# A change to a kernel

A Trainium2 kernel in Tile. Each change is traced through the code before it is run; then its result is given, and at the end why.

## The inputs

From the reference program:

~~~python
D_MODEL = 1024
BATCH = 1
SEQ = 512
DEPTH = 1
POOL_WINDOWS = (2, 4, 8, 16)
POOL_GROUPS = len(POOL_WINDOWS)
POOL_WIDTH = D_MODEL
POOL_GROUP = POOL_WIDTH // POOL_GROUPS
SGU_CHUNK = 128
SGU_WIDTH = D_MODEL
SGU_HEADS = 8
SGU_HEAD_DIM = SGU_WIDTH // SGU_HEADS
N_BRANCHES = 2
IN_WIDTH = POOL_WIDTH + 2 * SGU_WIDTH + N_BRANCHES * D_MODEL
D_FF = 2816
CONV_WIDTH = 3
PLE_DIM = 256
EPS = 1e-6
kernel_name = "hybrid_pool_sgu_convffn_ple"
_drawn_inputs = setup_inputs
def setup_inputs(seed: int = 0) -> dict:
    key = jax.random.key(seed)
    ks = jax.random.split(key, 24)
    f32 = jnp.float32
    L, D = DEPTH, D_MODEL
    def nrm(k, shape, scale):
        return jax.random.normal(k, shape, f32) * scale
    def gain(k, shape):
        return 1.0 + 0.05 * jax.random.normal(k, shape, f32)
    return {
        "x": nrm(ks[0], (BATCH, SEQ, D), 1.0),
        "p": nrm(ks[1], (DEPTH, BATCH, SEQ, PLE_DIM), 1.0),
        "mix_norm": gain(ks[2], (L, D)),
        "w_in": nrm(ks[3], (L, D, IN_WIDTH), D ** -0.5),
        "w_pool": nrm(ks[4], (L, POOL_GROUPS, POOL_GROUP, POOL_GROUP), POOL_GROUP ** -0.5),
        "pool_scale": gain(ks[5], (L, POOL_WIDTH)),
        "sgu_norm": gain(ks[6], (L, SGU_WIDTH)),
        "w_spatial": nrm(ks[7], (L, SGU_HEADS, SGU_CHUNK, SGU_CHUNK), 0.5 * SGU_CHUNK ** -0.5),
        "b_spatial": gain(ks[8], (L, SGU_HEADS, SGU_CHUNK)),
        "w_branch_a": nrm(ks[9], (L, POOL_WIDTH, D), POOL_WIDTH ** -0.5),
        "w_branch_b": nrm(ks[10], (L, SGU_WIDTH, D), SGU_WIDTH ** -0.5),
        "w_out": nrm(ks[11], (L, D, D), D ** -0.5),
        "ffn_norm": gain(ks[12], (L, D)),
        "w_up": nrm(ks[13], (L, D, 2 * D_FF), D ** -0.5),
        "conv_w": nrm(ks[14], (L, CONV_WIDTH, 2 * D_FF), CONV_WIDTH ** -0.5),
        "conv_b": nrm(ks[15], (L, 2 * D_FF), 0.02),
        "w_down": nrm(ks[16], (L, D_FF, D), D_FF ** -0.5),
        "ple_norm": gain(ks[17], (L, D)),
        "w_ple_gate": nrm(ks[18], (L, D, D), D ** -0.5),
        "w_ple": nrm(ks[19], (L, PLE_DIM, D), PLE_DIM ** -0.5),
        "final_norm": gain(ks[20], (D,)),
    }
def setup_inputs(seed=0):
    import zlib
    import numpy as np
    out = dict(_drawn_inputs(seed))
    spreads = {}
    factors = {'sgu_norm': 22.593,
     'b_spatial': 3.796,
     'conv_b': 4.319,
     'ple_norm': 74.622,
     'pool_scale': 4.297,
     'ffn_norm': 3.277}
    for name, (base, spread) in spreads.items():
        noise = np.random.default_rng([zlib.crc32(name.encode()), seed]).standard_normal(out[name].shape)
        drawn = base * np.exp(spread * noise) if base else spread * noise
        out[name] = __import__('jax').numpy.asarray(drawn.astype(out[name].dtype))
    for name, factor in factors.items():
        out[name] = (out[name] * factor).astype(out[name].dtype)
    return out
~~~

## The kernel

This version passes the check below. Lines that stand in the diff are not repeated here, as marked.

~~~python
from contextlib import ExitStack
import concourse.bass as bass
import concourse.tile as tile
from concourse import mybir
from concourse.masks import make_identity
F32 = mybir.dt.float32
F32R = mybir.dt.float32r
AF = mybir.ActivationFunctionType
ALU = mybir.AluOpType
PSUM = bass.MemoryType.PSUM
P = 128
T = 512
H = T // 2
D = 1024
KD = D // P
NT = T // P
FF = 2816
KF = FF // P
HEADS = 8
WINDOWS = (2, 4, 8, 16)
PAD = 16
EPS = 1e-6
# ... lines 23 to 123 stand in the diff
        if scale is None:
            S.copy(b[:, 0, :], src)
            V.tensor_tensor(b[:, 1, :], src, b[:, 0, :].bitcast(F32), op=ALU.subtract)
        else:
# ... lines 128 to 133 stand in the diff
        return pr[:, c + i:c + i + 1]
    ones = const.tile([P, P], F32, name="ones")
    V.memset(ones, 1.0)
    ones_r = const.tile([P, P], F32R, name="ones_r")
    S.copy(ones_r, ones)
    wake = pst.tile([P, P], F32, tag="st", name="wake")
    for _ in range(WAKE):
        PE.matmul(wake, ones, ones, start=True, stop=True)
    ident = const.tile([P, P], F32, name="ident")
    make_identity(nc, ident)
    neghalf = const.tile([P, NT], F32, name="neghalf")
    V.memset(neghalf, -0.5)
    edge = const.tile([P, len(WINDOWS), PAD], F32, name="edge")
    for gi, w in enumerate(WINDOWS):
        for t in range(w - 1):
            G.memset(edge[:, gi, t:t + 1], float(w) / float(t + 1))
    def rstd_of(ss):
        ms = small.tile([P, NT], F32, tag="ms", name="ms")
        V.tensor_scalar(ms, ss, 1.0 / D, EPS, op0=ALU.mult, op1=ALU.add)
        r = small.tile([P, NT], F32, tag="rt", name="rt")
        G.tensor_tensor(r, ms, neghalf, op=ALU.pow)
        return r
    class Norm:
        def __init__(self):
            self.acc = None
        def add(self, x):
            if self.acc is None:
                self.acc = tmp.tile([P, T], F32, tag="acc", name="acc", bufs=2)
                S.activation(self.acc, x, AF.Square)
            else:
                sq = work("sq")
                S.activation(sq, x, AF.Square)
                V.tensor_tensor(self.acc, self.acc, sq, op=ALU.add)
        def token(self):
            ss = pst.tile([P, NT], F32, tag="st", name="ss")
            for b in range(NT):
                PE.matmul(ss[:, b:b + 1], self.acc[:, b * P:(b + 1) * P], ones[:, 0:1], start=True, stop=True)
# ... lines 171 to 327 stand in the diff
        S.activation(cc, z, AF.Identity, scale=col(C_CW, 3 * i + 2), bias=col(C_CB, i))
        V.scalar_tensor_tensor(cc[:, 1:], z[:, :T - 1], col(C_CW, 3 * i + 1), cc[:, 1:],
                               op0=ALU.mult, op1=ALU.add)
        V.scalar_tensor_tensor(cc[:, 2:], z[:, :T - 2], col(C_CW, 3 * i), cc[:, 2:],
                               op0=ALU.mult, op1=ALU.add)
        return cc
    h = []
    for i in range(KF):
        a = conv(2 * i)
        S.activation(a, a, AF.Gelu)
        b = conv(2 * i + 1)
        V.tensor_tensor(a, a, b, op=ALU.mult)
        h.append(split(a))
# ... lines 341 to 420 stand in the diff
    a = {k: np.asarray(v) for k, v in i.items()}
# ... lines 422 to 427 stand in the diff
    up = ft(a["w_up"][0])
    cw, cb = a["conv_w"][0], a["conv_b"][0]
    def pairs(z):
        return np.stack([z[:KF], z[KF:]], 1).reshape(z.shape)
    cwt = pairs(cw.T.reshape(2 * KF, P, 3)).transpose(1, 0, 2).reshape(P, -1)
    cbt = pairs(cb.reshape(2 * KF, P)).T
    par = np.concatenate([cols(a["mix_norm"][0]), cols(a["pool_scale"][0]), cols(a["sgu_norm"][0]),
                          cols(a["ffn_norm"][0]), cols(a["ple_norm"][0]), cwt, cbt], 1)
    o = {
        "xT": a["x"][0].T.reshape(KD, P, T),
        "pT": a["p"][0, 0].T.reshape(2, P, T),
# ... lines 439 to 457 stand in the diff
    return {k: np.ascontiguousarray(o[k]) for k in _ORDER}
def kernel(**inputs):
    import concourse.bacc as bacc
    from concourse.bass_utils import run_bass_kernel_spmd
    arrays = _layout(inputs)
    nc = bacc.Bacc("TRN2", target_bir_lowering=False, num_devices=1)
    args = [nc.dram_tensor(f"in_{n}", arrays[n].shape, F32, kind="ExternalInput").ap() for n in _ORDER]
    out = nc.dram_tensor("out", (NT, P, D), F32, kind="ExternalOutput").ap()
    with tile.TileContext(nc) as tc, ExitStack() as ctx:
        trunk(ctx, tc, *args, out)
    r = run_bass_kernel_spmd(nc, [{f"in_{n}": arrays[n] for n in _ORDER}], core_ids=[0])
    return r.results[0]["out"].reshape(1, T, D)
~~~

## The check

Each version is built for the chip and then run in the instruction-level simulator with its race detector on. The run must end, and the outputs must be finite and agree with the reference within bounds. A version can fail by a data race, a semaphore race, a deadlock, NaN or inf, wrong values, a read of memory that it has not written, or a refusal by the build. The simulator fills memory that was never written with NaN and refuses most reads of bytes that still belong to an earlier tile. Tile gives a tile its slot at its first write; tiles of one tag take their slots in the order in which the code first writes them, while other ready work may be reordered; a deadlock over slots is found when the kernel is built. The race detector takes semaphore waits and drains, with what follows from them, as order. Queue order serves between TensorE's matmuls and transposes, except in the row-tile case below; on another engine it does not order a compute instruction's write after an earlier compute instruction's read, whatever the distance. It also counts as data races, when nothing orders them, two engines on one PSUM bank and 32-partition quadrant, reads included; two matmuls from different row tiles of one tiling mode into one bank and quadrant; and two Pool instructions in which different Q7 cores both read or both write the same 16 partitions, the cores being counted from each operand's start partition. A wait on an engine's compute instruction covers its earlier compute instructions. Most reads of SBUF or PSUM bytes last written under another tensor's name are refused, padding included.

## Change 1, to the kernel above

~~~diff
--- before.py
+++ after.py
@@ -23,101 +23,126 @@
 CW = 1024
 AHEAD = 2
 WAKE = 9
+NBLK = 37
+WB = 4
+HK = KD // 2
+LOADS = 4
 C_MIX, C_POOL, C_SGU, C_FFN, C_PLE = (8 * i for i in range(5))
 C_CW = 40
 C_CB = C_CW + 3 * 2 * KF
 NPAR = C_CB + 2 * KF
-def trunk(ctx, tc, xT, pT, wsT, par, bsp, w_p0, w_p1, w_v, w_u, w_ga, w_gb, w_pl,
+def trunk(ctx, tc, xT, pT, wsT, par, bsp, w_u0, w_u1, w_v, w_ga, w_gb, w_p, w_pl,
           w_a, w_b, w_o, w_up, w_dn, w_g, w_ple, gfin, out):
     nc = tc.nc
     const = ctx.enter_context(tc.tile_pool(name="const", bufs=1))
-    wp = ctx.enter_context(tc.tile_pool(name="wp", bufs=3))
-    xp = ctx.enter_context(tc.tile_pool(name="xp", bufs=8))
-    xgp = ctx.enter_context(tc.tile_pool(name="xgp", bufs=8))
-    blk = ctx.enter_context(tc.tile_pool(name="blk", bufs=22))
+    wp = ctx.enter_context(tc.tile_pool(name="wp", bufs=WB))
+    blk = ctx.enter_context(tc.tile_pool(name="blk", bufs=NBLK))
     tmp = ctx.enter_context(tc.tile_pool(name="tmp", bufs=1))
     small = ctx.enter_context(tc.tile_pool(name="small", bufs=2))
-    ps = ctx.enter_context(tc.tile_pool(name="ps", bufs=7, space=PSUM))
     pst = ctx.enter_context(tc.tile_pool(name="pst", bufs=1, space=PSUM))
+    ps = ctx.enter_context(tc.tile_pool(name="ps", bufs=5, space=PSUM))
+    psb = ctx.enter_context(tc.tile_pool(name="psb", bufs=1, space=PSUM))
     V, S, G, PE = nc.vector, nc.scalar, nc.gpsimd, nc.tensor
-    def chunk(src, cols=CW, keep=False, first=False):
-        raw = wp.tile([P, CW], F32, tag="raw", name="raw", bufs=3)
-        pool, th, tl = (blk, "blk", "blk") if keep else (wp, "hi", "lo")
-        hi = pool.tile([P, CW], F32R, tag=th, name="whi")
-        lo = pool.tile([P, CW], F32R, tag=tl, name="wlo")
-        nc.sync.dma_start(raw[:, :cols], src)
+    def block(name, shape=(2, T), dtype=F32):
+        return blk.tile([P, *shape], dtype, tag="blk", name=name)
+    def parts(raw, cols=CW, first=False):
+        hi = wp.tile([P, CW], F32R, tag="hi", name="whi")
+        lo = wp.tile([P, CW], F32R, tag="lo", name="wlo")
         (V.tensor_copy if first else S.copy)(hi[:, :cols], raw[:, :cols])
         V.tensor_tensor(lo[:, :cols], raw[:, :cols], hi[:, :cols].bitcast(F32), op=ALU.subtract)
         return hi, lo
     todo = []
+    loaded = []
     ready = []
+    def load_raw(src):
+        raw = block("raw", (CW,))
+        n = src.shape[-1]
+        nc.sync.dma_start(raw[:, :n], src)
+        return raw
     def plan(src, cols=CW, **kw):
-        todo.append((src, cols, kw))
-    def take(ahead=AHEAD):
-        while todo and len(ready) <= ahead:
-            src, cols, kw = todo.pop(0)
-            ready.append(chunk(src, cols, **kw))
+        got = []
+        todo.append((lambda: got.append(load_raw(src)), lambda: parts(got[0], cols, **kw)))
+    def plan_seven(w):
+        raw = {}
+        def unit(need, dst, kk, add=None):
+            def load():
+                if need:
+                    raw[need, kk] = load_raw(w["abdc".index(need), kk])
+            def cut():
+                t = raw[dst, kk]
+                if add:
+                    V.tensor_tensor(t, t, raw[add, kk], op=ALU.add)
+                return parts(t)
+            todo.append((load, cut))
+        for need, dst, add in (("a", "a", None), ("b", "a", "b"), ("c", "a", "c"), (None, "b", "c"),
+                               ("d", "a", "d"), (None, "d", None), (None, "c", None)):
+            for kk in range(2):
+                unit(need, dst, kk, add)
+    def prepare(loads=LOADS):
+        while todo and len(loaded) < loads:
+            load, cut = todo.pop(0)
+            load()
+            loaded.append(cut)
+        ready.append(loaded.pop(0)())
+    def take(ahead=AHEAD, loads=LOADS):
+        while (todo or loaded) and len(ready) <= ahead:
+            prepare(loads)
         return ready.pop(0)
+    flat = "p k f -> p (k f)"
     for k in range(KD):
-        plan(w_p0[k], 4 * P, first=k > 0)
-    flat = "p k f -> p (k f)"
+        plan(w_u0[k], 4 * P, first=k > 0)
     for f in range(KD - 4):
-        plan(w_p1[f].rearrange(flat))
-    for fh in range(2):
-        for kp in range(KD // 2):
-            plan(w_v[fh, kp].rearrange(flat))
-    for g2 in range(2):
+        plan(w_u1[f].rearrange(flat))
+    plan_seven(w_v)
+    plan_seven(w_ga)
+    plan_seven(w_gb)
+    def plan_map(g2):
         plan(w_pl[g2].rearrange("p g k d -> p (g k d)"))
-    for f in range(KD):
-        plan(w_ga[f].rearrange(flat))
-        plan(w_a[f].rearrange(flat))
-    for f in range(KD):
-        plan(w_u[f].rearrange(flat))
-    for f in range(KD):
-        plan(w_gb[f].rearrange(flat))
-        plan(w_b[f].rearrange(flat))
+    for i in range(KD):
+        plan(w_p[i].rearrange(flat))
+        plan(w_b[i // 4, i % 4].rearrange(flat))
+        if i in (4, 7):
+            plan_map(i // 5)
+    for i in range(KD):
+        plan(w_a[i // 4, i % 4].rearrange(flat))
     for f in range(KD):
         plan(w_o[f].rearrange(flat))
     for i in range(2 * KF):
         plan(w_up[i].rearrange(flat))
     DK = [(k0, min(8, KF - k0)) for k0 in range(0, KF, 8)]
-    for f in range(KD):
+    ORDER = [f for k in range(HK) for f in (k, HK + k)]
+    def plan_down(f, k0, n):
+        plan(w_dn[f, :, k0:k0 + n, :].rearrange(flat), n * P)
+    for f in ORDER[:-2]:
         for k0, n in DK:
-            plan(w_dn[f, :, k0:k0 + n, :].rearrange(flat), n * P)
+            plan_down(f, k0, n)
+    for k0, n in DK:
+        for f in ORDER[-2:]:
+            plan_down(f, k0, n)
     for k in range(2):
         plan(w_ple[k])
-    for k in range(KD):
-        plan(w_g[k], keep=True)
-    def mm3(o, w, a, first, last):
+    plan_seven(w_g)
+    def mm3(o, w, a, first, last, **kw):
         (wh, wl), (ah, al) = w, a
-        PE.matmul(o, wh, ah, start=first, stop=False)
-        PE.matmul(o, wh, al, start=False, stop=False)
-        PE.matmul(o, wl, ah, start=False, stop=last)
+        PE.matmul(o, wh, ah, start=first, stop=False, **kw)
+        PE.matmul(o, wh, al, start=False, stop=False, **kw)
+        PE.matmul(o, wl, ah, start=False, stop=last, **kw)
     def wslice(c, j, n=P):
         return c[0][:, j * n:(j + 1) * n], c[1][:, j * n:(j + 1) * n]
     def act(b, sl=slice(None)):
         return b[:, 0, sl], b[:, 1, sl]
     def work(name):
         return tmp.tile([P, T], F32, tag="work", name=name, bufs=8)
-    def padded(name):
-        t = tmp.tile([P, PAD + T], F32, tag="pad", name=name, bufs=4)
-        G.memset(t[:, :PAD], 0.0)
-        return t
     def bank():
         return ps.tile([P, T], F32, tag="mm", name="mm")
-    def project(chunks, acts):
-        o = bank()
-        n = len(acts)
-        k = 0
-        for c, m in chunks:
-            for j in range(m):
-                mm3(o, wslice(c, j), act(acts[k]), k == 0, k == n - 1)
-                k += 1
+    def proj8(acts, o=None):
+        o = bank() if o is None else o
+        c = take()
+        for k in range(KD):
+            mm3(o, wslice(c, k), act(acts[k]), k == 0, k == KD - 1)
         return o
-    def proj8(acts):
-        return project([(take(), KD)], acts)
     def split(src, scale=None):
-        b = blk.tile([P, 2, T], F32R, tag="blk", name="blk")
+        b = block("blk", (2, T), F32R)
         split_into(b, src, scale)
         return b
     def split_into(b, src, scale=None):
@@ -128,6 +153,8 @@
             S.activation(b[:, 0, :], src, AF.Copy, scale=scale)
             V.scalar_tensor_tensor(b[:, 1, :], src, scale, b[:, 0, :].bitcast(F32),
                                    op0=ALU.mult, op1=ALU.subtract)
+    def later(t, src):
+        V.tensor_copy(t, src)
     pr = const.tile([P, NPAR], F32, name="pr")
     nc.scalar.dma_start(pr[:, :KD], par[:, :KD])
     def col(c, i):
@@ -171,157 +198,275 @@
             return rstd_of(ss)
         def row(self, r):
             rb = pst.tile([P, T], F32, tag="st", name="rb")
-            dh = tmp.tile([P, PAD + T], F32R, tag="pad", name="dh", bufs=4)
-            dl = tmp.tile([P, PAD + T], F32R, tag="pad", name="dl", bufs=4)
+            dh, dl = (tmp.tile([P, T], F32R, tag="work", name=n, bufs=8) for n in ("dh", "dl"))
             for b in range(NT):
                 c = slice(b * P, (b + 1) * P)
                 V.tensor_scalar_mul(dh[:, c], ident, r[:, b:b + 1])
                 V.scalar_tensor_tensor(dl[:, c], ident, r[:, b:b + 1], dh[:, c].bitcast(F32),
                                        op0=ALU.mult, op1=ALU.subtract)
-            PE.matmul(rb, ones_r, dh[:, :T], start=True, stop=False)
-            PE.matmul(rb, ones_r, dl[:, :T], start=False, stop=True)
-            return rb
-        def row_sb(self, r):
-            rb = self.row(r)
+            PE.matmul(rb, ones_r, dh, start=True, stop=False)
+            PE.matmul(rb, ones_r, dl, start=False, stop=True)
             R = tmp.tile([P, T], F32, tag="R", name="R")
             S.copy(R, rb)
             return R
+    seeded = [psb.tile([P, T], F32, tag=f"sd{n}", name="sd") for n in range(2)]
+    def combine(k, s1, s2, E):
+        d = work("d").rearrange("p (a t) -> p a t", a=2)
+        e = work("e").rearrange("p (a t) -> p a t", a=2)
+        E.tensor_tensor(d[:, 0], s1[:, H:], s2[:, H:], op=ALU.subtract)
+        E.tensor_tensor(d[:, 1], d[:, 0], s1[:, :H], op=ALU.subtract)
+        E.tensor_tensor(e[:, 0], s1[:, :H], s1[:, H:], op=ALU.subtract)
+        E.tensor_tensor(e[:, 1], s2[:, :H], d[:, 1], op=ALU.add)
+        o = []
+        for src in (d, e):
+            t = block("cmb", (2, 2, H), F32R)
+            S.copy(t[:, :, 0], src)
+            V.tensor_tensor(t[:, :, 1], src, t[:, :, 0].bitcast(F32), op=ALU.subtract)
+            o.append(t)
+        return o
+    class Operand:
+        def __init__(self, whole, cmb):
+            self.whole, self.cmb = whole, cmb
+        def get(self, c, k, j):
+            if c in ("A11", "A12", "A22"):
+                t, c0 = self.whole[k + (HK if c[2] == "2" else 0)], H if c[1] == "2" else 0
+            else:
+                i = ("D", "S2", "S3", "E").index(c)
+                t, c0 = self.cmb[k][i // 2][:, i % 2], 0
+            return act(t, slice(c0 + j * P, c0 + (j + 1) * P))
+    def seven(op, drain, fill=(), tail=False):
+        fill = list(fill)
+        def product(o, c, first=False):
+            for kk in range(2):
+                w = take()
+                for j in range(2):
+                    for k2 in range(2):
+                        k = 2 * kk + k2
+                        mm3(o[j], op.get(c, k, j), wslice(w, k2, T), first and k == 0, k == HK - 1, skip_group_check=True)
+                if fill:
+                    fill.pop(0)()
+        a, c = [bank() for _ in range(2)], [None] * 2
+        product(a, "A11", first=True)
+        for j in range(2):
+            S.copy(seeded[j], a[j])
+        c = [bank() for _ in range(2)]
+        product(c, "D", first=True)
+        product(seeded, "S2")
+        u = [[work("u") for _ in range(2)] for _ in range(2)]
+        for j in range(2):
+            S.copy(u[0][j], seeded[j])
+        product(seeded, "S3")
+        for j in range(2):
+            S.copy(u[1][j], seeded[j])
+        for j in range(2):
+            V.tensor_tensor(u[1][j], c[j], u[1][j], op=ALU.subtract)
+            drain(1, j, 1, u[1][j], 0)
+        product(seeded, "A22")
+        for j in range(2):
+            drain(1, j, 0, seeded[j], 0)
+        product(a, "A12")
+        for j in range(2):
+            drain(0, j, 0, a[j], 0)
+        if not tail:
+            product(c, "E")
+            for j in range(2):
+                V.tensor_tensor(u[0][j], c[j], u[0][j], op=ALU.subtract)
+                drain(0, j, 1, u[0][j], 0)
+        else:
+            ws = [take() for _ in range(2)]
+            for j, c0, n in ((0, 0, T), (1, 0, H), (1, H, H)):
+                sl = slice(c0, c0 + n)
+                for k in range(HK):
+                    w = [z[:, sl] for z in wslice(ws[k // 2], k % 2, T)]
+                    mm3(c[j][:, sl], op.get("E", k, j), w, False, k == HK - 1, skip_group_check=True)
+                V.tensor_tensor(u[0][j][:, sl], c[j][:, sl], u[0][j][:, sl], op=ALU.subtract)
+                drain(0, j, 1, u[0][j][:, sl], c0)
+        for f in fill:
+            f()
+    def by_token(acts, fh, banks, kps, between=None):
+        for kp in kps:
+            c = take()
+            for b in range(NT):
+                for kk in range(2):
+                    k = 2 * kp + kk
+                    mm3(banks[b], act(acts[k], slice(b * P, (b + 1) * P)), wslice(c, kk, T), k == 0, k == KD - 1)
+    x2 = []
     x = []
     xg = []
     nm = Norm()
-    pool_o = [bank() for _ in range(4)]
+    uo = [bank() for _ in range(4)]
     def load(k):
-        xt = xp.tile([P, T], F32, tag="x", name="x")
-        nc.sync.dma_start(xt, xT[k])
-        x.append(xt)
-    src, cols, kw = todo.pop(0)
-    ready.append(chunk(src, cols, **kw))
+        if k % 2 == 0:
+            x2.append(block("x"))
+        x.append(x2[-1][:, k % 2])
+        nc.sync.dma_start(x[k], xT[k])
+    prepare(1)
     load(0)
     for k in range(KD):
         if k + 1 < KD:
             load(k + 1)
-        xt = x[k]
-        b = xgp.tile([P, 2, T], F32R, tag="xg", name="xg")
-        split_into(b, xt, col(C_MIX, k))
-        c = take(1)
+        b = split(x[k], col(C_MIX, k))
+        c = take(1, 1)
         for f in range(4):
-            mm3(pool_o[f], wslice(c, f), act(b), k == 0, k == KD - 1)
+            mm3(uo[f], wslice(c, f), act(b), k == 0, k == KD - 1)
         if k:
             nm.add(x[k - 1])
         xg.append(b)
     nm.add(x[KD - 1])
     nc.scalar.dma_start(pr[:, KD:], par[:, KD:])
     r_tok = nm.token()
-    pool_o.append(proj8(xg))
-    R = nm.row_sb(r_tok)
-    pool_o.append(proj8(xg))
-    wsm = blk.tile([P, HEADS, P], F32, tag="blk", name="wsm")
-    V.tensor_copy(wsm[:, 0, :1], x[KD - 1][:, :1])
-    nc.scalar.dma_start(wsm, wsT)
-    G.affine_select(wsm, wsm, pattern=[[0, HEADS], [1, P]], compare_op=ALU.is_ge, fill=0.0,
-                    base=0, channel_multiplier=-1)
-    bB = blk.tile([P, HEADS, P], F32, tag="blk", name="bB")
-    V.tensor_copy(bB[:, 0, :1], x[KD - 1][:, :1])
-    nc.scalar.dma_start(bB, bsp.rearrange("(o h) t -> o h t", o=1).to_broadcast([P, HEADS, P]))
-    pooled = []
+    uo.append(proj8(xg))
+    R = nm.row(r_tok)
+    uo.append(proj8(xg, seeded[0]))
+    uo.append(proj8(xg, seeded[1]))
+    uu = [block("u") for _ in range(KD // 2)]
+    cmb = []
+    def half(z, f):
+        return z[f // 2][:, f % 2]
     for f in range(KD):
-        o = pool_o[f] if f < len(pool_o) else proj8(xg)
-        z = padded("z")
-        V.tensor_tensor(z[:, PAD:], o, R, op=ALU.mult)
-        gi = f // 2
-        w = WINDOWS[gi]
-        cur, d = z, 1
-        while d < w:
-            nxt = padded("win")
-            V.tensor_tensor(nxt[:, PAD:], cur[:, PAD:], cur[:, PAD - d:PAD + T - d], op=ALU.add)
-            cur, d = nxt, 2 * d
-        V.tensor_tensor(cur[:, PAD:PAD + w - 1], cur[:, PAD:PAD + w - 1], edge[:, gi, :w - 1], op=ALU.mult)
-        pd = work("pd")
-        V.scalar_tensor_tensor(pd, cur[:, PAD:], 1.0 / w, z[:, PAD:], op0=ALU.mult, op1=ALU.subtract)
-        pooled.append(split(pd))
-    vt = [blk.tile([P, D], F32, tag="blk", name="vt") for _ in range(NT)]
+        o = uo[f] if f < len(uo) else proj8(xg)
+        u = half(uu, f)
+        V.tensor_tensor(u, o, R, op=ALU.mult)
+        S.activation(u, u, AF.Gelu)
+        if f % 2:
+            k = f // 2
+            s = []
+            for i in (k, HK + k):
+                s.append(work("sx"))
+                S.activation(s[-1], x[i], AF.Copy, scale=col(C_MIX, i))
+            cmb.append(combine(k, *s, V))
+    X = Operand(xg, cmb)
+    vt = [block("vt") for _ in range(NT)]
     vss = small.tile([P, 2, NT], F32, tag="vss", name="vss")
-    for fh in range(2):
-        os_ = [bank() for _ in range(NT)]
-        for kp in range(KD // 2):
-            c = take()
-            for b in range(NT):
-                for kk in range(2):
-                    k = 2 * kp + kk
-                    mm3(os_[b], act(xg[k], slice(b * P, (b + 1) * P)), wslice(c, kk, T), k == 0, k == KD - 1)
-        for b in range(NT):
-            vv = vt[b][:, fh * T:(fh + 1) * T]
-            S.activation(vv, os_[b], AF.Gelu, scale=r_tok[:, b:b + 1])
-            sq = work("sqv")
-            S.activation(sq, vv, AF.Square, accum_out=vss[:, fh, b:b + 1])
+    def drain_v(th, j, fh, src, c0):
+        b = 2 * th + j
+        S.activation(vt[b][:, fh], src, AF.Gelu, scale=r_tok[:, b:b + 1])
+        sq = work("sqv")
+        S.activation(sq, vt[b][:, fh], AF.Square, accum_out=vss[:, fh, b:b + 1])
+    seven(X, drain_v)
     vs = small.tile([P, NT], F32, tag="vs", name="vs")
     V.tensor_tensor(vs, vss[:, 0, :], vss[:, 1, :], op=ALU.add)
     rv = rstd_of(vs)
     for b in range(NT):
         V.tensor_scalar_mul(vt[b], vt[b], rv[:, b:b + 1])
+    wsm = block("wsm", (HEADS, P))
+    bB = block("bB", (HEADS, P))
+    for t, src in ((wsm, wsT), (bB, bsp.rearrange("(o h) t -> o h t", o=1).to_broadcast([P, HEADS, P]))):
+        later(t[:, 0, :1], uu[-1][:, 1, :1])
+        nc.scalar.dma_start(t, src)
+    G.affine_select(wsm, wsm, pattern=[[0, HEADS], [1, P]], compare_op=ALU.is_ge, fill=0.0,
+                    base=0, channel_multiplier=-1)
+    def head(f):
+        mx = bank()
+        for n in range(NT):
+            PE.matmul(mx[:, n * P:(n + 1) * P], vt[n].rearrange("p a t -> p (a t)")[:, f * P:(f + 1) * P], wsm[:, f, :],
+                      start=True, stop=True)
+        t_ = work("mx")
+        bb = bB[:, f:f + 1, :].to_broadcast([P, NT, P])
+        by_chunk = "p (n t) -> p n t"
+        V.scalar_tensor_tensor(t_.rearrange(by_chunk, n=NT), mx.rearrange(by_chunk, n=NT), col(C_SGU, f), bb,
+                               op0=ALU.mult, op1=ALU.add)
+        u = half(uu, f)
+        V.tensor_tensor(u, u, t_, op=ALU.mult)
+    def gate(op, fill=()):
+        g = [None] * NT
+        def drain(th, j, fh, src, c0):
+            b = 2 * th + j
+            if g[b] is None:
+                g[b] = block("sg")
+            S.activation(g[b][:, fh], src, AF.Sigmoid, scale=r_tok[:, b:b + 1])
+        seven(op, drain, fill)
+        return g
+    def nothing():
+        pass
+    ga = gate(X, [nothing] * 3 + [(lambda f=f: head(f)) for f in range(HEADS)])
+    gb = gate(X)
+    def pool(f):
+        o = proj8(xg)
+        z = work("z")
+        V.tensor_tensor(z, o, R, op=ALU.mult)
+        gi = f // 2
+        w = WINDOWS[gi]
+        cur, d = z, 1
+        while d < w:
+            nxt = work("win")
+            G.tensor_copy(nxt[:, :d], cur[:, :d])
+            V.tensor_tensor(nxt[:, d:], cur[:, d:], cur[:, :T - d], op=ALU.add)
+            cur, d = nxt, 2 * d
+        V.tensor_tensor(cur[:, :w - 1], cur[:, :w - 1], edge[:, gi, :w - 1], op=ALU.mult)
+        pd = work("pd")
+        V.scalar_tensor_tensor(pd, cur, 1.0 / w, z, op0=ALU.mult, op1=ALU.subtract)
+        return split(pd)
+    su = [split(half(uu, f)) for f in range(KD)]
+    pooled = []
     yp = []
-    for g2 in range(2):
+    def group_maps(g2):
         c = take()
         for gg in range(2):
             g = 2 * g2 + gg
             for dt in range(2):
                 o = bank()
                 for k in range(2):
-                    j = (gg * 2 + k) * 2 + dt
-                    mm3(o, wslice(c, j), act(pooled[2 * g + k]), k == 0, k == 1)
+                    mm3(o, wslice(c, (gg * 2 + k) * 2 + dt), act(pooled[2 * g + k]), k == 0, k == 1)
                 yp.append(split(o, col(C_POOL, 2 * g + dt)))
-    def gate(Rb, acts):
-        o = proj8(acts)
-        gt = work("gt")
-        V.tensor_tensor(gt, o, Rb, op=ALU.mult)
-        S.activation(gt, gt, AF.Sigmoid)
-        return gt
-    A = [blk.tile([P, 2, T], F32, tag="blk", name="A") for _ in range(KD // 2)]
-    for f in range(KD):
-        gt = gate(R, xg)
-        o = proj8(yp)
-        V.tensor_tensor(A[f // 2][:, f % 2, :], o, gt, op=ALU.mult)
-    su = []
-    for f in range(KD):
-        o = proj8(xg)
-        u = work("u")
-        V.tensor_tensor(u, o, R, op=ALU.mult)
-        S.activation(u, u, AF.Gelu)
-        mx = bank()
-        for n in range(NT):
-            PE.matmul(mx[:, n * P:(n + 1) * P], vt[n][:, f * P:(f + 1) * P], wsm[:, f, :], start=True, stop=True)
-        t_ = work("mx")
-        bb = bB[:, f:f + 1, :].to_broadcast([P, NT, P])
-        by_chunk = "p (n t) -> p n t"
-        V.scalar_tensor_tensor(t_.rearrange(by_chunk, n=NT), mx.rearrange(by_chunk, n=NT), col(C_SGU, f), bb,
-                               op0=ALU.mult, op1=ALU.add)
-        V.tensor_tensor(u, u, t_, op=ALU.mult)
-        su.append(split(u))
+    for i in range(KD):
+        pooled.append(pool(i))
+        fh = i // 4
+        if i % 4 == 0:
+            banks = [bank(), bank(), *seeded]
+        by_token(su, fh, banks, [i % 4])
+        if i % 4 == 3:
+            for b in range(NT):
+                V.tensor_tensor(gb[b][:, fh], banks[b], gb[b][:, fh], op=ALU.mult)
+        if i in (4, 7):
+            group_maps(i // 5)
+    for fh in range(2):
+        banks = [bank() for _ in range(NT)] if fh == 0 else [bank(), *seeded, bank()]
+        by_token(yp, fh, banks, range(KD // 2))
+        for b in range(NT):
+            V.tensor_tensor(ga[b][:, fh], banks[b], ga[b][:, fh], op=ALU.mult)
+            V.tensor_tensor(ga[b][:, fh], ga[b][:, fh], gb[b][:, fh], op=ALU.add)
+    x2.clear()
+    x.clear()
+    for k in range(KD):
+        if k % 2 == 0:
+            x2.append(block("x"))
+        x.append(x2[-1][:, k % 2])
+        later(x[k][:, :1], ga[0][:, 0, :1])
+        nc.scalar.dma_start(x[k], xT[k])
     m = []
-    for f in range(KD):
-        gt = gate(R, xg)
-        o = proj8(su)
-        V.tensor_tensor(gt, o, gt, op=ALU.mult)
-        V.tensor_tensor(gt, gt, A[f // 2][:, f % 2, :], op=ALU.add)
-        m.append(split(gt))
+    def turn(fs):
+        for f in fs:
+            tp = bank()
+            for b in range(NT):
+                PE.transpose(tp[:, b * P:(b + 1) * P], ga[b][:, f // 4, f % 4 * P:(f % 4 + 1) * P], ident)
+            m.append(split(tp))
     def residual(f, o, cg, nm=None):
-        xn = x[f]
-        V.tensor_tensor(xn, o, xn, op=ALU.add)
-        b = xgp.tile([P, 2, T], F32R, tag="xg", name="xg")
-        split_into(b, xn, col(cg, f))
+        V.tensor_tensor(x[f], o, x[f], op=ALU.add)
+        b = split(x[f], col(cg, f))
         if nm is not None:
-            nm.add(xn)
+            nm.add(x[f])
         return b
     nm = Norm()
-    xg = [residual(f, proj8(m), C_FFN, nm) for f in range(KD)]
-    def up():
-        return proj8(xg)
-    up_o = [up()]
+    xg = []
+    turn(range(HK))
+    c = [take(), take()]
+    for f in range(2):
+        for k in range(HK):
+            mm3(seeded[f], wslice(c[f], k), act(m[k]), k == 0, False)
+    turn(range(HK, KD))
+    for f in range(2):
+        for k in range(HK, KD):
+            mm3(seeded[f], wslice(c[f], k), act(m[k]), False, k == KD - 1)
+        xg.append(residual(f, seeded[f], C_FFN, nm))
+    for f in range(2, KD):
+        xg.append(residual(f, proj8(m), C_FFN, nm))
+    up_o = [proj8(xg)]
     r_tok = nm.token()
-    up_o.append(up())
-    R = nm.row_sb(r_tok)
+    up_o.append(proj8(xg))
+    R = nm.row(r_tok)
     def conv(i):
-        o = up_o[i] if i < len(up_o) else up()
+        o = up_o[i] if i < len(up_o) else proj8(xg)
         z = work("up")
         V.tensor_tensor(z, o, R, op=ALU.mult)
         cc = work("cc")
@@ -341,80 +486,91 @@
     pp = []
     for k in range(2):
         pt = work("pt")
+        later(pt[:, :1], h[0][:, 0, :1].bitcast(F32))
         nc.scalar.dma_start(pt, pT[k])
-        ph, pl = (tmp.tile([P, PAD + T], F32R, tag="pad", name=n, bufs=4)[:, :T] for n in ("ph", "pl"))
-        S.copy(ph, pt)
-        V.tensor_tensor(pl, pt, ph.bitcast(F32), op=ALU.subtract)
-        pp.append((ph, pl))
-    xg2 = []
-    for f in range(KD):
-        ch = [(take(), n) for _, n in DK]
-        xg2.append(residual(f, project(ch, h), C_PLE))
-    ple = [blk.tile([P, D], F32, tag="blk", name="ple") for _ in range(NT)]
+        pp.append(act(split(pt)))
+    gB = block("gB", (D,))
+    later(gB[:, :1], h[0][:, 0, :1].bitcast(F32))
+    nc.scalar.dma_start(gB, gfin.rearrange("(o f) -> o f", o=1).to_broadcast([P, D]))
+    whole = [None] * KD
+    cmb = []
+    def down(fs):
+        os_ = [bank() for _ in fs]
+        for k0, n in DK:
+            for o in os_:
+                c = take()
+                for k in range(n):
+                    mm3(o, wslice(c, k), act(h[k0 + k]), k0 + k == 0, k0 + k == KF - 1)
+        for f, o in zip(fs, os_):
+            V.tensor_tensor(x[f], o, x[f], op=ALU.add)
+    def operands(k):
+        s = []
+        for i in (k, HK + k):
+            s.append(work("sx"))
+            S.activation(s[-1], x[i], AF.Copy, scale=col(C_PLE, i))
+            whole[i] = split(s[-1])
+        cmb.append(combine(k, *s, V))
+    for f in ORDER[:-2]:
+        down([f])
+        if f >= HK:
+            operands(f - HK)
+    down(ORDER[-2:])
+    operands(HK - 1)
+    ple = [block("ple") for _ in range(NT)]
     c = [take() for _ in range(2)]
-    wg = []
     for b in range(NT):
-        wg += [take(), take()]
         for fh in range(2):
             o = bank()
             for k in range(2):
-                pk = [z[:, b * P:(b + 1) * P] for z in pp[k]]
-                mm3(o, pk, wslice(c[k], fh, T), k == 0, k == 1)
-            S.copy(ple[b][:, fh * T:(fh + 1) * T], o)
-    gB = blk.tile([P, D], F32, tag="blk", name="gB")
-    nc.scalar.dma_start(gB, gfin.rearrange("(o f) -> o f", o=1).to_broadcast([P, D]))
+                mm3(o, [z[:, b * P:(b + 1) * P] for z in pp[k]], wslice(c[k], fh, T), k == 0, k == 1)
+            S.copy(ple[b][:, fh], o)
     def rstd_1(sums):
         ms = small.tile([P, 1], F32, tag="fms", name="fms")
         V.tensor_scalar(ms, sums[0], 1.0 / D, EPS, op0=ALU.mult, op1=ALU.add)
         for s in sums[1:]:
             V.scalar_tensor_tensor(ms, s, 1.0 / D, ms, op0=ALU.mult, op1=ALU.add)
-        r = small.tile([P, 1], F32, tag="fr", name="fr", bufs=4)
+        r = small.tile([P, 1], F32, tag="fr", name="fr", bufs=8)
         G.tensor_tensor(r, ms, neghalf[:, :1], op=ALU.pow)
         return r
+    xt = []
+    r_emb = []
     for b in range(NT):
         tok = slice(b * P, (b + 1) * P)
-        last = b == NT - 1
-        if last:
-            groups = [[(bank(), 0)], [(bank()[:, :H], T)], [(bank()[:, :H], T + H)]]
-        else:
-            groups = [[(bank(), 0), (bank(), T)]]
-        xt = []
+        xt.append(block("xt"))
         xss = small.tile([P, 2], F32, tag="xss", name="xss")
         for fh in range(2):
             tp = bank()
             for j in range(4):
                 PE.transpose(tp[:, j * P:(j + 1) * P], x[4 * fh + j][:, tok], ident)
-            t_ = work("xt")
-            S.copy(t_, tp)
-            S.activation(tp, t_, AF.Square, accum_out=xss[:, fh:fh + 1])
-            xt.append(t_)
-        r_emb = rstd_1([xss[:, 0:1], xss[:, 1:2]])
-        fss = small.tile([P, 3], F32, tag="fss", name="fss")
-        n = 0
-        for group in groups:
-            for k in range(KD):
-                for ob, c0 in group:
-                    w = [z[:, c0:c0 + ob.shape[-1]] for z in wg[k]]
-                    mm3(ob, act(xg2[k], tok), w, k == 0, k == KD - 1)
-            for ob, c0 in group:
-                m = ob.shape[-1]
-                pc = ple[b][:, c0:c0 + m]
-                xc = xt[c0 // T][:, c0 % T:c0 % T + m]
-                S.activation(ob, ob, AF.Sigmoid, scale=r_emb)
-                V.tensor_tensor(pc, ob, pc, op=ALU.mult)
-                V.tensor_tensor(xc, xc, pc, op=ALU.add)
-                S.activation(ob, xc, AF.Square, accum_out=fss[:, n:n + 1])
-                V.tensor_tensor(pc, xc, gB[:, c0:c0 + m], op=ALU.mult)
-                n += 1
-        r = rstd_1([fss[:, i:i + 1] for i in range(n)])
-        for c0 in range(0, D, T):
-            ot = ple[b][:, c0:c0 + T]
-            if c0 and last:
-                S.activation(ot, ot, AF.Copy, scale=r)
-            else:
-                V.tensor_scalar_mul(ot, ot, r)
-            nc.sync.dma_start(out[b, :, c0:c0 + T], ot)
-_ORDER = ["xT", "pT", "wsT", "par", "bsp", "w_p0", "w_p1", "w_v", "w_u", "w_ga", "w_gb", "w_pl",
+            S.copy(xt[b][:, fh], tp)
+            S.activation(tp, xt[b][:, fh], AF.Square, accum_out=xss[:, fh:fh + 1])
+        r_emb.append(rstd_1([xss[:, 0:1], xss[:, 1:2]]))
+    fss = [small.tile([P, 3], F32, tag="fss", name="fss", bufs=NT) for _ in range(NT)]
+    seen = [0] * NT
+    done = [0] * NT
+    def drain_g(th, j, fh, src, c0):
+        b = 2 * th + j
+        n = src.shape[-1]
+        pc = ple[b][:, fh, c0:c0 + n]
+        xc = xt[b][:, fh, c0:c0 + n]
+        S.activation(src, src, AF.Sigmoid, scale=r_emb[b])
+        V.tensor_tensor(pc, src, pc, op=ALU.mult)
+        V.tensor_tensor(xc, xc, pc, op=ALU.add)
+        S.activation(src, xc, AF.Square, accum_out=fss[b][:, seen[b]:seen[b] + 1])
+        V.tensor_tensor(pc, xc, gB[:, fh * T + c0:fh * T + c0 + n], op=ALU.mult)
+        seen[b] += 1
+        done[b] += n
+        if done[b] == D:
+            r = rstd_1([fss[b][:, i:i + 1] for i in range(seen[b])])
+            for g in range(2):
+                ot = ple[b][:, g]
+                if g and b == 1:
+                    S.activation(ot, ot, AF.Copy, scale=r)
+                else:
+                    V.tensor_scalar_mul(ot, ot, r)
+                nc.sync.dma_start(out[b, :, g * T:(g + 1) * T], ot)
+    seven(Operand(whole, cmb), drain_g, tail=True)
+_ORDER = ["xT", "pT", "wsT", "par", "bsp", "w_u0", "w_u1", "w_v", "w_ga", "w_gb", "w_p", "w_pl",
           "w_a", "w_b", "w_o", "w_up", "w_dn", "w_g", "w_ple", "gfin"]
 def _layout(i):
     import numpy as np
@@ -422,6 +578,11 @@
     def ft(w):
         K, F = w.shape
         return w.reshape(K // P, P, F // P, P).transpose(2, 1, 0, 3)
+    def th(w):
+        return w.reshape(KD // 2, 2, P, 2, T).transpose(3, 0, 2, 1, 4)
+    def sv(w):
+        z = w.reshape(2, 2, 2, P, 2, T).transpose(0, 4, 1, 3, 2, 5)
+        return z.reshape(4, 2, P, 2 * T)
     def cols(v):
         return v.reshape(-1, P).T
     w_in = a["w_in"][0]
@@ -439,19 +600,19 @@
         "wsT": a["w_spatial"][0].transpose(2, 0, 1),
         "par": par,
         "bsp": a["b_spatial"][0],
-        "w_p0": w_in[:, :T].reshape(KD, P, T),
-        "w_p1": ft(w_in[:, T:D]),
-        "w_u": ft(w_in[:, D:2 * D]),
-        "w_v": w_in[:, 2 * D:3 * D].reshape(KD // 2, 2, P, 2, T).transpose(3, 0, 2, 1, 4),
-        "w_ga": ft(w_in[:, 3 * D:4 * D]),
-        "w_gb": ft(w_in[:, 4 * D:]),
+        "w_u0": w_in[:, D:D + T].reshape(KD, P, T),
+        "w_u1": ft(w_in[:, D + T:2 * D]),
+        "w_v": sv(w_in[:, 2 * D:3 * D]),
+        "w_ga": sv(w_in[:, 3 * D:4 * D]),
+        "w_gb": sv(w_in[:, 4 * D:]),
+        "w_p": ft(w_in[:, :D]),
         "w_pl": a["w_pool"][0].reshape(2, 2, 2, P, 256).transpose(0, 3, 1, 2, 4),
-        "w_a": ft(a["w_branch_a"][0]),
-        "w_b": ft(a["w_branch_b"][0]),
+        "w_a": th(a["w_branch_a"][0]),
+        "w_b": th(a["w_branch_b"][0]),
         "w_o": ft(a["w_out"][0]),
         "w_up": pairs(up),
         "w_dn": ft(a["w_down"][0]),
-        "w_g": a["w_ple_gate"][0].reshape(KD, P, D),
+        "w_g": sv(a["w_ple_gate"][0]),
         "w_ple": a["w_ple"][0].reshape(2, P, D),
         "gfin": a["final_norm"],
     }
~~~

### Trace

1. Hunks, in order.
 - Header: adds `NBLK = 37`, `WB = 4`, `LOADS = 4`. Pools `xp` and `xgp` go. `blk` grows from 22 to 37 slots and `wp` has 4. PSUM becomes `pst` 1, `ps` 5, `psb` 2 tags.
 - Weights: raw weights move to tag `blk`. `prepare` keeps up to four loaded units. `plan_seven` builds 14 units per matrix, with in-place sums.
 - Helpers: `later`, `row` with `dh`/`dl` in tag `work`, `combine`, `Operand`, `seven`, `by_token`.
 - Body: u first, v and both gates by `seven`, pool and branches after, x reloaded, `turn`, `down`/`operands`, then the last `seven` with `drain_g`.
 - `_layout`: `th` and `sv`; w_in is cut to match.

2. Is the seven-product algebra right? `sv` gives index 0..3 = (k1f1, k1f2, k2f1, k2f2), and `"abdc".index` names them a, b, d, c. The weights met are a; a+b; a+b+c; b+c; a+b+c+d; d; c. `combine` gives D=A21-A22, S2=D-A11, S3=A11-A21, E=A12+S2.
 - u0 = A11·a + S2(a+b+c) = D·a + S2(b+c).
 - u1 = D·a - A22(b+c).
 - c-u1 = D·b + A22(b+c) = A21·b + A22·c, drained as (1,·,1).
 - The A22 product gives A21·a + A22·d.
 - The A12 product gives A11·a + A12·d.
 - The E product minus u0 gives A11·b + A12·c.
 All four quadrants are correct.

3. Do the unstarted products add? `S.copy(seeded[j], a[j])` is a ScalarE write. The Trainium skill's PSUM page says such writes leave the written bits alone, and that a matmul without `first_mm` adds where the bit is set. `proj8(xg, seeded[0])` and `proj8(xg, seeded[1])` earlier wrote all 512 columns with `start`. `by_token` and the w_o matmuls do so again before the last `seven`. No other tile shares those banks, so the copied seed is added to.

4. PSUM count: 1 + 5 + 2 = 8 banks. In `gate`, a and c take four `ps` slots and `head` takes the fifth. In the u phase four banks plus one `proj8` fill five, and the eighth projection waits on `uo[0]`, read at f=0. By-token accumulation holds two `ps` slots across `pool` calls, which leaves three. These counts fit.

5. SBUF bytes per partition: blk 37·4096 = 151552; wp 8·4096 = 32768; tmp 16384 + 4096 + 2048 = 22528; const about 2.7 KiB (pr 216·4 = 864, three 512s, edge 256, neghalf); small under 1 KiB with 32-byte padding. The sum is about 210300, against about 208 KiB. It fits.

6. Weight slots `hi`/`lo`, 4 each: after a `take` two are ready and one is in use. The paired takes (`c = [take(), take()]`) hold two in use and two ready, which is four. No further take happens before those two are consumed.

7. Tag `blk`, 37 slots, with live tiles counted in code order.
 - u phase end: xg 8, x 4, uu 4, cmb 8, raw 5 = 29.
 - v: xg 8, cmb 8, uu 4, raw at most 8, vt 4: at most 32.
 - ga: xg 8, cmb 8, uu 4, vt 4, wsm and bB 2, raw 8 = 34 before the first drain. The g tiles come when raw has fallen to about 4.
 - pool, i=6: xg 8, ga 4, gb 4, su 4, yp 4, pooled 3, raw 4 = 31.
 - up, conv(42): xg 8, x 4, h 21, raw 4 = 37, exactly full. xg ends with the last `proj8`, before h[21] is written.
 Nothing exceeds 37 so far.

8. The down phase, same tag. Standing tiles: `h` has KF = 22 tiles, each `split` being [P,2,512] of 4 bytes in `blk`. x has 4, since `residual` and `down` update it in place and the final transposes still read it. `pp` has 2, because `pp.append(act(split(pt)))` now uses `blk`. `gB` has 1. That is 29, and none ends before the last downs: every `down` walks `h[k0 + k]` over all of DK, `pp` feeds ple afterwards, and `gB` is read in `drain_g`.

9. What does `operands(k)` add? `whole[i] = split(s[-1])` twice, and `combine` calls `block("cmb", ...)` twice: four `blk` tiles, all read only by the last `seven`. ORDER = [0,4,1,5,2,6,3,7], so `operands(0)` follows f=4, `operands(1)` follows f=5 and `operands(2)` follows f=6, all before `down(ORDER[-2:])`, the last reader of h.
 - After operands(0): 29 + 4 = 33, plus three loaded, uncut raws = 36.
 - operands(1): four more make 40 in code order.

10. Can reordering rescue it? The three loaded raws may be cut early, since `parts` needs only `hi`/`lo` slots that finishing matmuls free. That gives 33 + 4 = 37 with no raw left. The next weight load, `raw = block("raw", (CW,))`, is first written after the operands(1) tiles in the same tag, so it cannot go ahead of them. It finds 37 of 37 held. A slot can come free only from h, which needs the remaining downs, which need that very load. Even with no raw at all, operands(2) reaches 29 + 12 = 41. Deferring the operands past the downs is closed by the first-write order within the tag: later raws queue behind them.

11. Could a standing tile end earlier? The k0-outer order in `down(ORDER[-2:])` frees h progressively, but all its loads are first written after the operands(1) tiles in the same tag. `xg` from the up phase is already gone and was not counted. `m`, `ga` and `yp` ended long before. The shortage stands on the printed lines.

12. Remaining places, briefly. The unit order in `todo` matches the takes: w_p, w_b, then the map at i=4 and i=7. `th` matches `w_b[i // 4, i % 4]`. The tail slices of E write columns already started by D. `u` plus the `sqv`, `mx` and `win` tiles stay within 8 `work` slots. VectorE subtracts take one PSUM input each.

13. Weighing: algebra, written bits, banks and bytes hold. The `blk` tag needs at least 41 tiles live at once where 37 exist, on any schedule that keeps first-write order. The scheduler should find a circular wait over slots when the kernel is built, in the down projection around operands(1), before any value is computed. The forecast is a deadlock.

Verdict before the run: it deadlocks (chance of passing: 5 in 100).

### Result

The version deadlocked.

~~~text
DeadlockException: Deadlock detected!
Tile raw_5072 (needed by I-5073, InstDMACopy from kernel.py::60) is waiting for a slot of tag 'blk' of pool 'blk' (bufs=37); all of that tag's slots are held by blk_3006, blk_3085, blk_3164, blk_3243, blk_3322, blk_3401, blk_3480, blk_3559, blk_3638, blk_3717, blk_3796, blk_3875, blk_3954, blk_4033, blk_4112, blk_4191, blk_4270, blk_4349, blk_4428, blk_4507, blk_4586, blk_4665, blk_4671, blk_4677, blk_4857, blk_4862, blk_5051, blk_5056, cmb_4871, cmb_4874, cmb_5065, cmb_5068, gB_4680, x_2521, x_2526, x_2531, x_2536.
If the tiles on a line above must be live at the same time, raise bufs= for their tag or give some of them another tag.
  line 627, in kernel: with tile.TileContext(nc) as tc, ExitStack() as ctx:
~~~

## Trying a fix

Steps 8 to 10 found it. The holders match: 28 `blk_` names are 22 h, 2 pp and 8 operand tiles less the 4 `cmb_`; with `gB_4680` and 4 `x_` that is 37, and `raw_5072` waits. The operands must be written after the last reader of h.

~~~diff
--- before.py
+++ after.py
@@ -513,8 +513,7 @@
     for f in ORDER[:-2]:
         down([f])
-        if f >= HK:
-            operands(f - HK)
     down(ORDER[-2:])
-    operands(HK - 1)
+    for k in range(HK):
+        operands(k)
     ple = [block("ple") for _ in range(NT)]
     c = [take() for _ in range(2)]
~~~

The downs now hold 29 standing tiles plus about four raws. Every raw they need precedes the operands, so h can end. Then x, pp, gB, 16 operand tiles and ple make 27; with pp gone and xt written, 29 plus five raws is 34. The last product peaks near 33 once x ends. Each `operands` call needs four of eight `work` slots. The remaining risk is a value or race fault that the deadlock hid. Chance of passing: 83 in 100.

The patched version passed the check.

The run shows that the deadlock is gone, and the check found no fault behind it; the patched version was not run on a chip. It cures the fault by writing the first three `operands` calls after all the downs, which the slots do not demand of `operands(0)`. "The operands must be written after the last reader of h" is too strong: `operands(0)` alone makes 33 and leaves four slots for raws. A version that keeps `operands(0)` in its place was not run.

## Why change 1 failed

The deciding rule is the check's: tiles of one tag are first written in the order of the code. A weight load whose tile shares a tag with long-lived operands written before it in the code therefore cannot pass them, even when it is a load that `h` needs in order to end. Before the change, raws had their own tag `raw` with three slots in `wp`, so no raw weight tile took a `blk` slot.

On a chip. The build stops while the instructions are being ordered, so no program exists and nothing reaches a chip.

The trace in hindsight. Steps 8 to 10 decided it. Step 13 is false where it says "needs at least 41 tiles live at once": 41 is the code-order sum at `operands(2)`, which is not reached; the build stops at 37 held plus one raw, 38. Step 10's rule that a later raw cannot pass earlier first writes of its tag held. Steps 2 to 6 raised no fault, and their code passes in the patched version.

To carry over. When streamed weight loads share a tag with long-lived tiles, count at each load the tiles written before it in the code that cannot end until it has run, and leave a slot for the load.
